# A change to a kernel

A Trainium2 kernel in raw Bass. Each change is traced through the code before it is run; then its result is given, and at the end why.

## The inputs

From the reference program:

~~~python
D_MODEL = 1024
BATCH = 1
SEQ = 256
DEPTH = 1
HEAD_DIM = 64
BRANCH_WIDTH = D_MODEL // 2
N_BRANCHES = 4
N_HEADS = BRANCH_WIDTH // HEAD_DIM
SSM_HEADS = N_HEADS
SSM_GROUPS = 2
SSM_STATE = 128
SSM_CONV = 4
SSM_CHUNK = 256
SSM_BC = SSM_GROUPS * SSM_STATE
SSM_CONV_DIM = BRANCH_WIDTH + 2 * SSM_BC
MOBA_BLOCK = 256
MOBA_TOPK = 3
MOBA_Q_CHUNK = 64
FOX_Q_BLOCK = 128
SWA_WINDOW = 128
SWA_KV_HEADS = 2
REL_BUCKETS = 32
REL_MAX_EXACT = REL_BUCKETS // 2
REL_MAX_DISTANCE = 1024
N_BIAS_HEADS = 2 * N_HEADS
D_FF = 256 * math.ceil(8 * D_MODEL / 3 / 256)
NORM_EPS = 1e-6
SPLIT_SIZES = (
    BRANCH_WIDTH,
    SSM_CONV_DIM,
    SSM_HEADS,
    3 * BRANCH_WIDTH,
    3 * BRANCH_WIDTH,
    N_HEADS,
    BRANCH_WIDTH,
    2 * SWA_KV_HEADS * HEAD_DIM,
    N_BRANCHES * D_MODEL,
)
D_IN_PROJ = sum(SPLIT_SIZES)
SPLIT_POINTS = [int(v) for v in np.cumsum(SPLIT_SIZES)[:-1]]
D_CONV = 1024
CONV_WIDTH = 31
RWKV_HEAD = 64
RWKV_HEADS = D_MODEL // RWKV_HEAD
def setup_inputs(seed=0):
    out = dict(first_inputs(seed))
    for name, value in second_inputs(seed + 1).items():
        if name != "x":
            out[name + "_2"] = value
    return out
def setup_inputs(seed=0):
    import zlib
    import numpy as np
    out = dict(_drawn_inputs(seed))
    spreads = {}
    factors = {'conv_b': 4.322,
     'sinks': 4.054,
     'ada_b_2': 8.0,
     'conv_b_2': 8.0,
     'conv_ln_g_2': 6.812,
     'conv_ln_b_2': 64.0,
     'rwkv_w2_2': 8.0,
     'rwkv_a0_2': 8.0,
     'rwkv_k_k_2': 18.558,
     'rwkv_k_a_2': 6.25,
     'rwkv_gn_g_2': 4.464,
     'rwkv_gn_b_2': 59.559}
    for name, (base, spread) in spreads.items():
        noise = np.random.default_rng([zlib.crc32(name.encode()), seed]).standard_normal(out[name].shape)
        drawn = base * np.exp(spread * noise) if base else spread * noise
        out[name] = jnp.asarray(drawn.astype(out[name].dtype))
    for name, factor in factors.items():
        out[name] = (out[name] * factor).astype(out[name].dtype)
    return out
~~~

## The kernel

This version passes the check below. Parts that the changes do not touch are left out, as marked.

~~~python
import math
from contextlib import ExitStack
import numpy as np
import concourse.bass as bass
from concourse import mybir
F32 = mybir.dt.float32
ACT = mybir.ActivationFunctionType
ALU = mybir.AluOpType
AX = mybir.AxisListType
T = 256
D = 1024
P = 128
# ... lines 13 to 15 left out
HD = 64
NH = W // HD
PAIRS = NH // 2
N_BR = 4
# ... lines 20 to 26 left out
R_PAIRS = D // P
CHUNK = 64
# ... lines 29 to 38 left out
def columns(*fields):
    at, out = 0, {}
# ... lines 41 to 50 left out
CCOL, NCCOL = columns(("ident", P), ("flip", P), ("upper", P), ("ones", P), ("upper2", P),
# ... lines 52 to 56 left out
NFIRST = CCOL["first"]
def shape_constants():
# ... lines 59 to 69 left out
    put("first", (i == t) | (i == t - 1) & (t % 2 == 1))
    for l in range(1, LEVELS):
        n = 1 << l
        at = CCOL["within"] + (l - 1) * CHUNK
        c[:, at:at + CHUNK] = (i == t) | (i // (2 * n) == t // (2 * n)) & (t // n % 2 == 0) & (i // n % 2 == 1)
# ... lines 75 to 85 left out
    gmask = np.zeros((2 * NH, 3 * P))
    gmask[:, dist < 0] = NEG
    gmask[NH:2 * NH, dist >= SWA_WINDOW] = NEG
    put("gmask", gmask)
# ... lines 90 to 97 stand in the diff
    def __init__(self, sem, by=1):
        self.sem, self.by, self.n, self.value = sem, by, 0, {}
    def step(self, name):
        self.n += self.by
        assert self.value.get(name, self.n) == self.n, name
        self.value[name] = self.n
        return self.sem, self.by
    def upto(self, name):
        return self.sem, self.value.get(name, 1)
# ... lines 107 to 112 left out
def build(nc, a, out):
    with ExitStack() as ctx:
# ... lines 115 to 120 left out
        in_slot = [tally(f"loads_into_slot{n}", 16) for n in range(N_SLOTS)]
# ... lines 122 to 134 left out
        bank = [ctx.enter_context(nc.psum_tensor(f"bank{n}", [P, 512], F32)) for n in range(8)]
        slots = sb("slots", P, N_SLOTS, D)
        slot = [slots[:, n, :] for n in range(N_SLOTS)]
        hT = sb("hT", P, KT, T)
# ... lines 139 to 148 left out
        th = sb("th", P, T)
# ... lines 150 to 156 left out
        def view3(ap, n):
            return ap.rearrange("p (a b) -> p a b", b=n)
# ... lines 159 to 167 left out
        def carve(*shape, rows=P):
            n = int(np.prod(shape))
            v = arena[0:rows, used[0]:used[0] + n]
            used[0] += n
            assert used[0] <= ARENA, used[0]
            if len(shape) == 2:
                v = v.rearrange("p (a b) -> p a b", a=shape[0])
            elif len(shape) == 3:
                v = v.rearrange("p (a b c) -> p a b c", a=shape[0], b=shape[1])
            return v
# ... lines 178 to 231 left out
        DOWN = FF_TILES // 2
        LATE = DOWN - 5
        BY_PRODUCT = DOWN - 3
# ... lines 235 to 252 left out
        def tokens(t):
            return slice(t * P, (t + 1) * P)
        def columns_half(h):
            return slice(h * 512, (h + 1) * 512)
# ... lines 257 to 267 left out
        def down_sums(j):
            s = 8 + 2 * (j % 2)
            first = slot[9 if j == DOWN - 1 else s]
            second = late_t[j - LATE] if j >= LATE else slot[s + 1]
            return first[:, 0:512], first[:, 512:], second[:, 0:512], second[:, 512:]
        omu = small[:, 56:81]
        used[0] = 0
        YR, CU, OG, GC, GR = (carve(KT, T) for _ in range(5))
# ... lines 276 to 281 left out
        low = carve(T)
# ... lines 283 to 296 left out
        Nt, Xs, Gs = (carve(CHUNKS, CHUNK) for _ in range(3))
        Zs, Mt, tokV = ([carve(CHUNKS, CHUNK) for _ in range(2)] for _ in range(3))
        RBK, tokBK = ([carve(2 * CHUNKS, CHUNK) for _ in range(2)] for _ in range(2))
        Fs, Sd = carve(HD), carve(HD)
# ... lines 301 to 306 stand in the diff
        bt = [slot[9 + n // 2][:, n % 2 * 512:(n % 2 + 1) * 512].rearrange("p (k n) -> p k n", n=P) for n in range(4)]
        bs = [slot[11][:, 0:512], slot[11][:, 512:], adaA[:, 2 * D:2 * D + 512]]
        def own_gates(j, n):
            at, far = 3 * KT * T + j * T + n * P, KT * T + (P if n == 0 else -P)
            return arena[:, at:at + 2 * far].rearrange("p (a b) -> p a b", a=2)[:, :, 0:P]
# ... lines 312 to 320 left out
        cv2 = hT
        ytok = hT[:, :, :].rearrange("p k n -> p (k n)").rearrange("p (t d) -> p t d", t=TT)
        NW = 17
        BQ, BK, BV, CV, CQ, CK, DQ, XS, ZS = range(9)
        SLICE = (0, 1, 2, 5, 3, 4, 6, 7, 8)
        S = {b + str(hh): (bank[n][:, 0:P], bank[n][:, P:3 * P]) for b, hh, n in (("b", 0, 2), ("b", 1, 6), ("c", 0, 3), ("c", 1, 7), ("d", 0, 4))}
# ... lines 327 to 331 left out
        NR = 9
        R_, K_, V_, VAL, GATE, OGP, ROG, GCP, GRP = range(NR)
        LNSUM, LNVAR = NR, NR + 1
        LAST = R_PAIRS - 1
        NEXT, OWN = (VAL, GATE, K_, R_, V_), (OGP, ROG, GCP, GRP)
        ORDER = [(w, 0) for w in NEXT]
# ... lines 338 to 340 left out
        PLACE = {wq: n for n, wq in enumerate(ORDER)}
        def proj(w, q):
            return half(PLACE[w, q] % 2)
# ... lines 344 to 347 left out
        def gate_sums(i, n):
            free = [gates[:, k:k + 2, :] for k in range(16, 8 * N_BR, 2) if k >= 8 * (i + 1)]
# ... lines 350 to 359 left out
        def cst2_of(name, n=CHUNK, off=0):
            at = CCOL[name] - NFIRST + off
# ... lines 362 to 370 left out
        def flat(tile):
            return tile.rearrange("p c n -> p (c n)")
# ... lines 373 to 400 left out
        def pe_pre(e):
# ... lines 402 to 416 left out
            for n in range(4):
                e.wait_ge(*in_slot[n].upto(f"pre.w{n}"))
                project(e, half(n), slot[n], hT).then_inc(*pe.step(f"bc{n}"))
            e.wait_ge(*in_slot[4].upto("pre.w4"))
            project(e, half(4), slot[4], hT).then_inc(*pe.step("dk"))
# ... lines 422 to 450 left out
        def weigh_two(e, i, one, two):
            def parts(what, hh):
# ... lines 453 to 457 left out
                at = "bc".index(what) * P + hh * HD
# ... lines 459 to 468 left out
        def pe_heads(e, i):
            def gate_pair(n):
                even, odd = GATE_SLOTS[n]
                one, two = gate_banks(i)
                s2, s3, s4 = gate_sums(i, n)
                low, high = hT[:, 0:4, :], hT[:, 4:8, :]
# ... lines 475 to 492 left out
            def qk_pair(b):
                even, odd = QK_SLOTS[b]
                one, two = qk_banks(i)
                s2, s3, s4 = gate_sums(i - 1, "bc".index(b))
                low, high = hT[:, 0:4, :], hT[:, 4:8, :]
# ... lines 498 to 702 left out
        def pe_gate_up(e, n):
            g, u = raw_slots(n)
            one, two = (view3(bank[2 * (n % 2) + b][:, :], P) for b in range(2))
            s1, s2, s3, s4 = weight_sums(n)
            t1, t2, t3, t4 = ht
            low, high = hT[:, 0:4, :], hT[:, 4:8, :]
# ... lines 709 to 713 left out
            quarter_product(e, bank[4 + n % 2][:, 0:P], slot[g][:, 0:512], low[:, :, tokens(0)]).then_inc(*pe.step(f"pa.{n}"))
# ... lines 715 to 717 left out
            quarter_product(e, one[:, 1, :], s2, t2).then_inc(*pe.step(f"p26.{n}"))
# ... lines 719 to 776 left out
        def pe_norm34(e):
# ... lines 778 to 798 left out
            e.wait_ge(*in_slot[VAL].upto("rw%d.0" % VAL))
            half_project(e, proj(VAL, 0), slot[VAL], 0)
            e.wait_ge(*in_slot[GATE].upto("rw%d.0" % GATE))
            half_project(e, proj(GATE, 0), slot[GATE], 0)
            turn_tokens_of(e, "norm4", 6, 1)
            low_rank_half(1).then_inc(*pe.step("lora"))
            half_project(e, proj(VAL, 0), slot[VAL], 1).then_inc(*pe.step(f"p{VAL}.0"))
            half_project(e, proj(GATE, 0), slot[GATE], 1).then_inc(*pe.step(f"p{GATE}.0"))
# ... lines 807 to 823 left out
                    end = e.matmul(out[r, c, :], chunks(src)[r, c, :], by[r, :], start=True, stop=True)
            return end
        def read_out(e, n):
            if n >= 0:
# ... lines 828 to 833 stand in the diff
                    name = {VAL: "hv", GATE: "cth", R_: "own.r", K_: "own.k", V_: "own.v", GCP: "gc", GRP: "gr"}[w]
                    e.wait_ge(*act.upto(f"{name}.{q}"))
        def projection(e, w, q):
            n = PLACE[w, q]
            e.wait_ge(*in_slot[w].upto(f"rw{w}.{q}"))
            read_out(e, n - 2)
            for k in range(KT):
                end = e.matmul(proj(w, q), slot[w][:, k * P:(k + 1) * P], hT[:, k, :], start=k == 0, stop=k == KT - 1)
                if k == KT - 1:
                    end.then_inc(*pe.step(f"p{w}.{q}"))
# ... lines 844 to 849 stand in the diff
            first, second = (slot[w] for w in (GCP, GRP))
            parts = ((one, 0, first[:, 0:512], low[:, :, tokens(0)]), (one, 1, first[:, 512:], high[:, :, tokens(0)]), (one, 2, bs[0], bt[1]),
                     (two, 0, second[:, 0:512], bt[0]), (two, 1, bs[1], bt[2]), (two, 2, bs[2], high[:, :, tokens(1)]), (two, 3, second[:, 512:], bt[3]))
            for n, (out, at, w, rhs) in enumerate(parts):
                if n == 0:
                    e.wait_ge(*in_slot[GCP].upto(f"rw{GCP}.{q}"))
                    read_out(e, PLACE[GCP, q] - 2)
                if n == 2:
                    e.wait_ge(*dve.upto("bt4"))
                    e.wait_ge(*dve.upto(f"bs4.{q}"))
                if n == 3:
                    read_out(e, PLACE[GRP, q] - 2)
                for k in range(4):
                    end = e.matmul(out[:, at, :], w[:, k * P:(k + 1) * P], rhs[:, k, :], start=k == 0, stop=k == 3)
                    if k == 3 and n in (2, 6):
                        end.then_inc(*pe.step(f"b126.{q}" if n == 2 else f"p{GRP}.{q}"))
                    if k % 2:
                        yield
        def layer_sum(e, w, src):
            if w == LNSUM:
                e.wait_ge(*dve.upto(f"taps.{LAST}"))
            else:
                e.wait_ge(*act.upto("ln.sq"))
            read_out(e, PLACE[w, LAST] - 2)
            for k in range(KT):
                end = e.matmul(proj(w, LAST), ones, src[:, k, :], start=k == 0, stop=k == KT - 1)
                if k == KT - 1:
                    end.then_inc(*pe.step("ln.sum" if w == LNSUM else "ln.var"))
                yield
        EARLY = {0: (9, 2), 1: (10, 3), 2: (11, 4), 3: (3, 0), 4: (4, 1)}
        def early_output(e, m):
            s, b = EARLY[m]
            e.wait_ge(*in_slot[s].upto(f"wr{m}"))
            if m == 0:
                e.wait_ge(*dve.upto(f"Z5.{LAST}"))
                e.wait_ge(*dve.upto(f"YR.{LAST - 2}"))
            if m == 1:
                e.wait_ge(*act.upto(f"X4.{LAST}"))
            if m == 2:
                e.wait_ge(*act.upto(f"tok.{LAST}"))
            if m == 3:
                e.wait_ge(*dve.upto("ln.ms"))
                e.wait_ge(*act.upto(f"gr.{LAST}"))
            for k in range(KT - 2):
                e.matmul(half(b), slot[s][:, k * P:(k + 1) * P], YR[:, k, :], start=k == 0, stop=False)
                yield
        def pe_first(e):
            for _ in projection(e, K_, 0):
# ... lines 898 to 901 left out
            low_rank_mm(e, 0).then_inc(*pe.step("low.0"))
            for _ in projection(e, R_, 0):
# ... lines 904 to 910 left out
            for _ in projection(e, V_, 0):
                pass
        def behind(e, j):
# ... lines 914 to 921 stand in the diff
                yield from projection(e, ROG, j)
                yield from layer_sum(e, LNSUM, CU)
                yield from projection(e, GCP, j)
            else:
                yield from layer_sum(e, LNVAR, lnq)
                yield from projection(e, GRP, LAST)
                for m in range(3):
                    yield from early_output(e, m)
        def pe_rwkv(e, j):
            p = j - 1
            levels, chain, more = j < R_PAIRS, j > 0, j < LAST
            steps = behind(e, j)
            gaps = FILL_FIRST if j == 0 else FILL if more else FILL_LAST if levels else FILL_END
# ... lines 935 to 1040 left out
            if more:
                low_rank_mm(e, j + 1).then_inc(*pe.step(f"low.{j + 1}"))
# ... lines 1043 to 1108 left out
        OUT_Z = (6, 7, 8, 1, 9, 10, 11, 3)
        def last_product(e, m, j, c=slice(0, 512)):
            even, odd = mT[:, 2 * j, :], mT[:, 2 * j + 1, :]
            first, second = OUT_Z[2 * j], OUT_Z[2 * j + 1]
# ... lines 1113 to 1141 left out
        CONV_BANKS = [view3(bank[b][:, :], P) for b in (6, 7)]
        def conv_rows(n):
            return mT[:, 2 * n:2 * n + 2, :].rearrange("p a (t b) -> p (a t) b", b=P)
        def conv_pair(e, n):
            (even, _), (odd, _) = OUT_C[2 * n], OUT_C[2 * n + 1]
            one, two = CONV_BANKS
            s2, s3, s4 = cs[n % 2]
            low, high = CU[:, 0:4, :], CU[:, 4:8, :]
# ... lines 1150 to 1322 left out
        def act_squares(e, tag, t, src, rows, at, order=(0, 1)):
# ... lines 1324 to 1362 left out
        def act_norm34(e):
# ... lines 1364 to 1368 left out
            def scaled(t):
                e.wait_ge(*pe.upto(f"norm4.turn{2 * t}"))
                for k in range(4):
                    e.activation(hT[:, k, tokens(t)], turned(4 + 2 * t, k), ACT.Identity, bias=mod[:, k:k + 1],
                                 scale=gsg[:, k:k + 1]).then_inc(*act.step(f"norm4.s{k}.{t}"))
# ... lines 1374 to 1386 left out
        def act_low_rank(e, j):
            e.wait_ge(*pe.upto(f"low.{j}"))
            if j:
                e.wait_ge(*dve.upto(f"R.{j - 1}"))
            e.activation(lw, bank[4][:, 0:T], ACT.Tanh, scale=0.5).then_inc(*act.step(f"lw.tanh.{j}"))
            e.activation(aT, bank[4][:, T:2 * T], ACT.Tanh, bias=a0h[:, j:j + 1], scale=0.5).then_inc(*act.step(f"a.tanh.{j}"))
        def act_decays(e, j):
            e.wait_ge(*pe.upto(f"cw.{j}"))
            if j == 0:
                e.wait_ge(*pool.upto("ex.first"))
            e.activation(en, bank[4][:, 0:T], ACT.Exp, bias=mid[:, 0:1], scale=-1.0).then_inc(*act.step(f"en.{j}"))
            e.activation(eI, chunks(bank[4][:, 0:T]), ACT.Exp, bias=mid[:, 1:2]).then_inc(*act.step(f"ex.{j}"))
            e.activation(eT[:, j * CHUNKS:(j + 1) * CHUNKS], bank[4][:, CHUNK - 1:T:CHUNK], ACT.Exp).then_inc(*act.step(f"eT.{j}"))
        def act_keys(e, j):
            e.wait_ge(*dve.upto(f"sh.k.{j}"))
            e.activation(rn, kT, ACT.Square, scale=PC("k_k", j)).then_inc(*act.step(f"kk.sq.{j}"))
# ... lines 1403 to 1405 left out
        def act_a(e, j):
# ... lines 1407 to 1409 left out
            e.activation(t1, aT, ACT.Identity, bias=oka[:, j:j + 1], scale=kah[:, j:j + 1]).then_inc(*act.step(f"t1.{j}"))
# ... lines 1411 to 1415 left out
        def act_pad(e, n, w, j):
# ... lines 1417 to 1421 left out
            e.activation(pads[n][:, 1:], proj(w, j), ACT.Copy).then_inc(*act.step(f"pad.{n}.{j}"))
            m = j + 8 * "rkv".index(n)
            e.activation(XW[n], proj(w, j), ACT.Copy, scale=omu[:, m:m + 1]).then_inc(*act.step(f"own.{n}.{j}"))
        def act_value(e, q):
# ... lines 1426 to 1428 left out
            e.activation(hv, proj(VAL, q), ACT.Copy, scale=0.5).then_inc(*act.step(f"hv.{q}"))
        def act_gate(e, q):
# ... lines 1431 to 1433 left out
            e.activation(cth, proj(GATE, q), ACT.Tanh, scale=0.5).then_inc(*act.step(f"cth.{q}"))
        def act_output(e, j):
# ... lines 1436 to 1438 left out
            e.activation(Oc, half(6), ACT.Copy).then_inc(*act.step(f"Oc.{j}"))
            e.activation(osq, half(6), ACT.Square, scale=HD ** -0.5).then_inc(*act.step(f"osq.{j}"))
# ... lines 1441 to 1451 left out
        def act_rwkv(e, j):
            p = j - 1
            levels, chain, more, last = j < R_PAIRS, j > 0, j < LAST, j == LAST
            def inverted(l):
                e.wait_ge(*dve.upto(f"Z{l}.{j}"))
                e.activation(all_columns_of(Xs, 0, 2 ** l), columns_of(half(3), 0, 2 ** l), ACT.Copy).then_inc(*act.step(f"X{l}.{j}"))
            def faded(c):
                e.wait_ge(*dve.upto(f"St{c}.{p}"))
                e.activation(Sd, St[:, c - 1, :], ACT.Copy, scale=eT[:, p * CHUNKS + c:p * CHUNKS + c + 1]).then_inc(*act.step(f"Sd{c}.{p}"))
            def half_gate(w, to, name, q):
                e.wait_ge(*pe.upto(f"p{w}.{q}"))
                e.activation(to, proj(w, q), ACT.Tanh, scale=0.5).then_inc(*act.step(f"{name}.{q}"))
            if j == 0:
                act_value(e, 1)
            if levels:
                e.wait_ge(*pe.upto(f"N.{j}"))
                e.activation(Nt, chunks(bank[2][:, 0:T]), ACT.Copy).then_inc(*act.step(f"N.{j}"))
                e.activation(tokV[j % 2], chunks(bank[2][:, T:]), ACT.Copy).then_inc(*act.step(f"tokV.{j}"))
            if j == 0:
                act_gate(e, 1)
            if levels and chain:
                for w, to in (("gc", GC[:, p, :]), ("gr", GR[:, p, :])):
                    e.wait_ge(*dve.upto(f"bq1221.{p}"))
                    e.activation(to, to, ACT.Tanh, scale=0.5).then_inc(*act.step(f"{w}.{p}"))
# ... lines 1476 to 1481 left out
            if more:
# ... lines 1483 to 1487 left out
            if last:
                half_gate(OGP, OG[:, j, :], "og.th", j)
# ... lines 1490 to 1495 left out
            if levels:
                inverted(2)
            if more:
# ... lines 1499 to 1501 left out
            if last:
                half_gate(ROG, rg[j % 3], "rg.th", j)
            if levels:
# ... lines 1505 to 1508 left out
            if more:
                act_kk(e, j + 1)
            if 1 < j < R_PAIRS:
                act_group_norm(e, j - 2)
# ... lines 1513 to 1526 stand in the diff
                e.wait_ge(*dve.upto("ln.c1"))
                e.activation(lnq[:, 4:8, :], CU[:, 4:8, :], ACT.Square).then_inc(*act.step("ln.sq"))
            if levels and chain:
                act_output(e, p)
            if levels:
                if more:
                    e.wait_ge(*pe.upto(f"b126.{j}"))
                    e.activation(GC[:, j, P:], gate_banks_of(j)[0][:, 0, :], ACT.Copy).then_inc(*act.step(f"bp1.{j}"))
                else:
                    half_gate(GCP, GC[:, j, :], "gc", j)
                if more:
                    pass
            else:
                half_gate(GRP, GR[:, LAST, :], "gr", LAST)
                for k in range(4):
                    e.wait_ge(*dve.upto(f"ln.b{k}"))
                    e.activation(cv2[:, k, :], CU[:, k, :], ACT.Tanh, scale=0.5).then_inc(*act.step(f"ln.th{k}"))
                act_output(e, p)
        def act_out(e):
            for k in range(4, KT):
                e.wait_ge(*dve.upto(f"ln.b{k}"))
                e.activation(cv2[:, k, :], CU[:, k, :], ACT.Tanh, scale=0.5).then_inc(*act.step(f"ln.th{k}"))
# ... lines 1549 to 1551 left out
            def deviation(t):
                e.wait_ge(*dve.upto(f"norm5.ms{t}"))
                e.activation(sums[:, 6 + t:7 + t], sums[:, 6 + t:7 + t], ACT.Sqrt, scale=1.0 / D).then_inc(*act.step(f"norm5.sd{t}"))
            for n in range(KT // 2):
                e.wait_ge(*pe.upto(f"c126.{n}"))
                e.activation(conv_rows(n)[:, 1, :], CONV_BANKS[0][:, 0, :], ACT.Copy).then_inc(*act.step(f"cp1.{n}"))
# ... lines 1558 to 1560 left out
            e.activation(uz, bank[DOWN_BANK[1]][:, :], ACT.Copy).then_inc(*act.step("uz"))
# ... lines 1562 to 1570 left out
            e.activation(ytok[:, 1, 512:], ytok[:, 1, 512:], ACT.Copy, scale=sums[:, 9:10]).then_inc(*act.step("y1.1"))
# ... lines 1572 to 1582 left out
        def dve_norm1(e):
# ... lines 1584 to 1596 left out
            for k in range(0, KT, 2):
                e.wait_ge(*pe.upto(f"norm1.turn{k}"))
                e.tensor_scalar(hT[:, k, :], half(k % 4), PC("norm_mix", k), None, ALU.mult).then_inc(*dve.step(f"norm1.h{k}"))
# ... lines 1600 to 1610 left out
        def dve_pre(e):
# ... lines 1612 to 1625 left out
            e.tensor_tensor(v, ps_small, row[:, 0:2 * NH].unsqueeze(1).to_broadcast([P, TT, 2 * NH]), ALU.add).then_inc(*dve.step("sp.v0"))
# ... lines 1627 to 1662 left out
        def dve_heads(e, i):
# ... lines 1664 to 1684 left out
            def weights(hh):
# ... lines 1686 to 1689 left out
                for n, b in enumerate("bcd"):
                    for t in range(TT):
                        at, m = (0, P) if t == 0 else (P + 1, T)
# ... lines 1693 to 1716 left out
            def slice_sums(n):
                even, odd = GATE_SLOTS[n]
                s2, s3, s4 = gate_sums(i, n)
                a11, a12, a21, a22 = (slot[s][:, columns_half(h)] for s in (even, odd) for h in range(2))
# ... lines 1721 to 1748 left out
            def qk_sums(b, i):
                even, odd = QK_SLOTS[b]
                s2, s3, s4 = gate_sums(i - 1, "bc".index(b))
                a11, a12, a21, a22 = (slot[s][:, columns_half(h)] for s in (even, odd) for h in range(2))
# ... lines 1753 to 1976 left out
        def dve_first_sums(e, n):
            q, one = ffq[n % 2], view3(bank[2 * (n % 2)][:, :], P)
# ... lines 1979 to 2071 left out
        def dve_norm34(e):
            dve_block1_rows(e, 0)
            for t in range(TT):
# ... lines 2075 to 2080 left out
                first, last = (2 * t + h for h in order)
# ... lines 2082 to 2116 left out
            e.tensor_tensor(low, padz[:, 0:T], padz[:, 1:], ALU.subtract).then_inc(*dve.step("lora.d"))
# ... lines 2118 to 2122 left out
            e.tensor_copy(AL[HD:P, :], low[HD:P, :]).then_inc(*dve.step("AL"))
# ... lines 2124 to 2184 left out
        def group_norm(e, g):
# ... lines 2186 to 2190 left out
            e.tensor_tensor(YR[:, g, :], Oc, rg[g % 3], ALU.mult).then_inc(*dve.step(f"YR.{g}"))
        def dve_first(e):
# ... lines 2193 to 2208 left out
            quarter_sums(e, bt, "bt", (act.upto("norm4.s3.1"), dve.upto("norm4.s7.1"), pe.upto("lora")))
        def dve_rwkv(e, j):
            p, g = j - 1, j - 2
            levels, chain, more, last, end = j < R_PAIRS, j > 0, j < LAST, j == LAST, j == R_PAIRS
# ... lines 2213 to 2229 left out
            def turned(l):
                if l:
                    e.wait_ge(*pe.upto(f"XZ{l}.{j}"))
                    e.transpose(flat(Zs[j % 2]), half(3)).then_inc(*dve.step(f"Z{l}.{j}"))
                else:
                    e.wait_ge(*pool.upto(f"Z0.{j}"))
                    e.transpose(flat(Xs), flat(Zs[j % 2])).then_inc(*dve.step(f"X0.{j}"))
            def inverted(l):
                e.wait_ge(*pe.upto(f"XZ{l}.{j}"))
# ... lines 2239 to 2248 stand in the diff
                    e.wait_ge(*in_slot[GCP].upto(f"rw{GCP}.{j}"))
                    e.wait_ge(*in_slot[GRP].upto(f"rw{GRP}.{j}"))
                    e.tensor_tensor(bs[1], a11, a21, ALU.subtract).then_inc(*dve.step(f"bs3.{j}"))
                elif k == 1:
                    e.wait_ge(*dve.upto(f"bs3.{j}"))
                    e.tensor_tensor(a21, a21, a22, ALU.add).then_inc(*dve.step(f"bs1.{j}"))
                elif k == 2:
                    e.wait_ge(*dve.upto(f"bs1.{j}"))
                    e.tensor_tensor(bs[0], a21, a11, ALU.subtract).then_inc(*dve.step(f"bs2.{j}"))
                else:
                    e.wait_ge(*dve.upto(f"bs2.{j}"))
                    e.tensor_tensor(bs[2], a12, bs[0], ALU.subtract).then_inc(*dve.step(f"bs4.{j}"))
            def first_quarter(q):
                e.wait_ge(*act.upto(f"bp1.{q}"))
                e.tensor_tensor(own_gates(q, 0), GC[:, q, P:].unsqueeze(1).to_broadcast([P, 2, P]), gate_banks_of(q)[0][:, 1:3, :],
                                ALU.add).then_inc(*dve.step(f"bq11.{q}"))
            def other_quarters(q):
                two = gate_banks_of(q)[1]
                e.wait_ge(*pe.upto(f"p{GRP}.{q}"))
                e.wait_ge(*dve.upto(f"bq11.{q}"))
                e.tensor_tensor(own_gates(q, 1), GR[:, q, P:].unsqueeze(1).to_broadcast([P, 2, P]), two[:, 0:2, :],
# ... lines 2270 to 2276 left out
            if levels and chain:
# ... lines 2278 to 2284 left out
            if levels:
                e.wait_ge(*pe.upto(f"bonus.{j}"))
                e.tensor_tensor(bonus[j % 3], vT, half(5), ALU.mult).then_inc(*dve.step(f"bonus.{j}"))
                taps(e, j, *((14, 16) if not j else (18, 21) if more else (18, 20)))
                turned(0)
                taps(e, j, *((16, 18) if not j else (21, 27) if more else (20, 22)))
# ... lines 2291 to 2294 left out
            if levels:
# ... lines 2296 to 2299 left out
                taps(e, j, 18, 23)
            if levels:
                e.wait_ge(*pe.upto(f"M.{j}"))
# ... lines 2303 to 2310 stand in the diff
                join_taps(e, j)
                conv_input(e, j + 1)
                taps(e, j + 1, 0, 4)
            if end:
# ... lines 2315 to 2319 left out
            if levels:
                grown(2)
            if chain:
                state(2)
# ... lines 2324 to 2333 stand in the diff
                conv_input(e, j + 1)
                taps(e, j + 1, 0, 2)
            elif more:
                taps(e, j + 1, 4, 10)
            if more:
                operand_k(e, j + 1)
            if last:
                taps(e, j, 27, CONV2)
                join_taps(e, j)
                og_silu()
            if end:
                e.wait_ge(*pe.upto("ln.var"))
                e.tensor_scalar(rsc, proj(LNVAR, LAST), 1.0 / D, 1e-5, ALU.mult, ALU.add).then_inc(*dve.step("ln.ms"))
# ... lines 2347 to 2349 left out
            if levels:
# ... lines 2351 to 2356 left out
            if levels:
                e.wait_ge(*pe.upto(f"RBK.{j}"))
                e.tensor_tensor(RBK[j % 2], chunks(bank[5][:, :]), each(cst2_of("up"), 2 * CHUNKS), ALU.mult).then_inc(*dve.step(f"RBK.{j}"))
                turned(3)
            if more:
                shift(e, "r", j + 1)
# ... lines 2363 to 2368 stand in the diff
                e.wait_ge(*dve.upto("ln.rs"))
                layer_scale(e, 0, 4)
                layer_shift(e, 0, 2)
            if chain:
                state(3)
            if levels:
                grown(4)
            if chain:
                forced(3)
# ... lines 2378 to 2385 stand in the diff
                if not chain:
                    taps(e, j + 1, 6, 10)
            if 1 < j < R_PAIRS:
                group_norm_scale(e, g)
            if last:
                e.wait_ge(*pe.upto("ln.sum"))
                e.tensor_scalar(t1, proj(LNSUM, LAST), 1.0 / D, None, ALU.mult).then_inc(*dve.step("ln.mean"))
            if end:
                layer_shift(e, 2, 4)
                layer_scale(e, 4, 7)
            if chain:
                solved(3)
            if levels:
# ... lines 2399 to 2405 stand in the diff
                e.tensor_tensor(CU[:, 4:8, :], CU[:, 4:8, :], t1.unsqueeze(1).to_broadcast([P, 4, T]), ALU.subtract).then_inc(*dve.step("ln.c1"))
# ... lines 2407 to 2412 stand in the diff
            if end:
                layer_scale(e, 7, 8)
                layer_shift(e, 4, 8)
# ... lines 2416 to 2419 left out
        def conv_slice_sum(e, n, k):
            (even, _), (odd, _) = OUT_C[2 * n], OUT_C[2 * n + 1]
            s2, s3, s4 = cs[n % 2]
            a11, a12, a21, a22 = (slot[s][:, columns_half(h)] for s in (even, odd) for h in range(2))
            if k == 0:
# ... lines 2425 to 2428 left out
                e.tensor_tensor(s3, a11, a21, ALU.subtract).then_inc(*dve.step(f"cs3.{n}"))
            elif k == 1:
                e.wait_ge(*dve.upto(f"cs3.{n}"))
                e.tensor_tensor(a21, a21, a22, ALU.add).then_inc(*dve.step(f"cs1.{n}"))
            elif k == 2:
                e.wait_ge(*dve.upto(f"cs1.{n}"))
                e.tensor_tensor(s2, a21, a11, ALU.subtract).then_inc(*dve.step(f"cs2.{n}"))
            else:
                e.wait_ge(*dve.upto(f"cs2.{n}"))
                e.tensor_tensor(s4, a12, s2, ALU.subtract).then_inc(*dve.step(f"cs4.{n}"))
# ... lines 2439 to 2447 left out
        def layer_gate(e, lo, hi):
            for k in range(lo, hi):
                e.wait_ge(*act.upto(f"ln.th{k}"))
                e.scalar_tensor_tensor(out=CU[:, k, :], in0=cv2[:, k, :], scalar=1.0, in1=CU[:, k, :], op0=ALU.add, op1=ALU.mult).then_inc(*dve.step(f"ln.si{k}"))
            for k in range(lo, hi):
                e.wait_ge(*dve.upto(f"ln.si{k}"))
                e.tensor_tensor(CU[:, k, :], CU[:, k, :], OG[:, k, :], ALU.mult).then_inc(*dve.step(f"ln.y{k}"))
        def dve_out(e):
            def conv_out(n):
# ... lines 2457 to 2459 left out
                e.tensor_tensor(q[:, 1:3, :], q[:, 3:4, :].to_broadcast([P, 2, P]), two[:, 0:2, :], ALU.add).then_inc(*dve.step(f"cu43.{n}"))
# ... lines 2461 to 2660 left out
            e.tensor_tensor(Zs[j % 2], Nt, each(cst2_of("first")), ALU.mult).then_inc(*pool.step(f"Z0.{j}"))
# ... lines 2662 to 2664 left out
        def pool_last(e):
            for j in range(KT // 2):
                s, even, odd = mz[j], mT[:, 2 * j, :], mT[:, 2 * j + 1, :]
                first, second = OUT_Z[2 * j], OUT_Z[2 * j + 1]
# ... lines 2669 to 2675 left out
            for j in range(KT // 2):
                first, second = OUT_Z[2 * j], OUT_Z[2 * j + 1]
# ... lines 2678 to 2698 left out
        def load(e, n, src, name, rows=P, width=D):
            to = slot[n][0:rows, 0:width]
# ... lines 2701 to 2716 left out
        def sp_heads(e, i):
# ... lines 2718 to 2730 left out
            def head_load(n, i):
                last = {BQ: "qb", BK: "kb", CQ: "qc", CK: "kc", DQ: "g5734.1", BV: "vbc", CV: "vbc", XS: "g5734.3", ZS: "g5734.3"}
                first = {BQ: "bc0", BK: "bc1", BV: "bc2", CV: "bc3", CQ: "dk"}
# ... lines 2734 to 2737 left out
                elif n in first:
                    e.wait_ge(*pe.upto(first[n]))
# ... lines 2740 to 2742 left out
                for hh, r in enumerate(HEAD_ROWS):
                    src = a["w_heads"][(i // 2 + 2 * hh) * NW + SLICE[DQ], :, :]
                    e.dma_start(view3(slot[DQ], P)[:, :, r], view3(src, P)[:, :, HEAD_ROWS[i % 2]]).then_inc(
# ... lines 2746 to 2749 left out
            more = i < PAIRS - 1
# ... lines 2751 to 2794 left out
        def sp_mix(e):
            free = {0: f"q5734.b.{PAIRS - 1}", 1: f"q5734.b.{PAIRS - 1}", 2: f"vbc.{PAIRS - 1}", 3: f"vbc.{PAIRS - 1}"}
            for m in range(KT):
                for b in BRANCHES:
                    e.wait_ge(*pe.upto(f"br{b}.{m - 1}" if m else free[b]))
# ... lines 2800 to 2804 left out
        def sp_block2_constants(e, n):
            if n == 4:
                e.dma_start(grow, a["g_final"].to_broadcast([P, D])).then_inc(*in_g.step("g"))
# ... lines 2808 to 2823 left out
        def sp_ffn(e):
            free = (f"br0.{KT - 1}", f"br1.{KT - 1}", f"br2.{KT - 1}", f"br3.{KT - 1}")
            for n in range(FF_TILES):
                for h, what in enumerate("gu"):
# ... lines 2828 to 2832 left out
                    else:
                        e.wait_ge(*pe.upto(free[s] if n < PLAIN else f"u{n - 4}" if n < 4 + PLAIN else f"p5734.{n - 4}"))
                    load(e, s, a["w_gu"][2 * n + h, :, :], f"w{what}{n}")
                sp_block2_constants(e, n)
            for j in range(DOWN):
                e.wait_ge(*pe.upto(f"p5734.{FF_TILES - 4 + j}" if j < 4 else f"down{3 if j == DOWN - 1 else j - 4}"))
                for h, (to, loads) in enumerate(down_rows(j)):
                    e.dma_start(to, a["w_down"][(2 * j + h) * P:(2 * j + h + 1) * P, :]).then_inc(*loads.step(f"wd{2 * j + h}"))
                if j == DOWN - 2:
                    e.wait_ge(*pe.upto(f"down{LATE - 1}"))
                    load(e, N_SLOTS - 1, a["w_lora"], "wlora")
        def sp_rwkv(e):
            free = {R_: f"down{LATE}", K_: f"down{LATE}", VAL: f"down{BY_PRODUCT - 1}", V_: f"down{BY_PRODUCT - 1}",
# ... lines 2846 to 2853 stand in the diff
                load(e, w, a["w_rwkv"][j * NR + w, :, :], f"rw{w}.{j}")
            for w in (R_, K_, VAL, V_, GATE, ROG, GRP, OGP, GCP):
                load_projection(w, 0)
            for w in NEXT:
                load_projection(w, 1)
            for j in range(1, R_PAIRS):
                if j < LAST:
# ... lines 2861 to 2864 left out
        def sp_out(e):
# ... lines 2866 to 2869 left out
            e.wait_ge(*pe.upto(f"p{GRP}.{LAST - 1}"))
            for m in range(3):
                load_rwkv(m, EARLY[m][0])
            e.wait_ge(*pe.upto(f"p{VAL}.{LAST}"))
            load_rwkv(3, EARLY[3][0])
            e.wait_ge(*pe.upto(f"p{GATE}.{LAST}"))
            load_rwkv(4, EARLY[4][0])
            for m, before in enumerate((K_, R_, V_, OGP, ROG, GCP, GRP)):
                e.wait_ge(*pe.upto(f"p{before}.{LAST}"))
# ... lines 2879 to 2884 left out
            for k, before in enumerate(("c5734.2", "c5734.2", "c5734.3", "c5734.3", "r0", "r1", "r2", "r3")):
                e.wait_ge(*pe.upto(before))
                load(e, OUT_Z[k], a["w_out2"][:, :, k * P:(k + 1) * P].rearrange("n p c -> p n c"), f"wz{k}")
            for name, by in (("y0.0", dve), ("y0.1", dve), ("y1.1", act), ("y1.0", dve)):
                t, h = int(name[1]), int(name[3])
                e.wait_ge(*by.upto(name))
                e.dma_start(out[t * P:(t + 1) * P, columns_half(h)], ytok[:, t, columns_half(h)]).then_inc(*to_out.step(name))
# ... lines 2892 to 2989 left out
~~~

## The check

Each version is built for the chip and then run in the instruction-level simulator with its race detector on. The run must end, and the outputs must be finite and agree with the reference within bounds. A version can fail by a data race, a semaphore race, a deadlock, NaN or inf, wrong values, a read of memory that it has not written, or a refusal by the build. The simulator fills memory that was never written with NaN and refuses most reads of bytes that still belong to an earlier tile.

## Change 1, to the kernel above

~~~diff
--- before.py
+++ after.py
@@ -90,8 +90,8 @@
     put("cmask", np.where(r + q > P - 1, -NEG, 0.0))
     put("mid", np.tile(np.array([[-MID, MID, 64e-5]]), (P, 1)))
     return c
-FILL = (0, 12, 11, 12, 11, 13, 13)
-FILL_FIRST = (14, 9, 9, 10, 10, 10, 10)
+FILL = (0, 11, 11, 11, 11, 12, 12)
+FILL_FIRST = (13, 9, 9, 9, 9, 9, 10)
 FILL_LAST = (0, 6, 5, 5, 5, 5, 6)
 FILL_END = (0, 3, 3, 2, 3, 3, 3, 3, 3, 3, 3, 3, 2)
 class Tally:
@@ -301,6 +301,8 @@
         Us, St = carve(CHUNKS, HD), carve(CHUNKS - 1, HD)
         bonus, rg = ([carve(T) for _ in range(3)] for _ in range(2))
         Oc, osq, grs, hv, cth = (carve(T) for _ in range(5))
+        oraw = carve(4, P)
+        osum = [carve(512) for _ in range(3)]
         rT, kT, vT = (XW[n] for n in "rkv")
         eE, eI = ex[:, :, 0:CHUNK], ex[:, :, 1:]
         mid = cst[:, CCOL["mid"]:CCOL["mid"] + 3]
@@ -828,6 +830,8 @@
                 w, q = ORDER[n]
                 if w in (GCP, GRP) and q < LAST:
                     e.wait_ge(*dve.upto(f"bq11.{q}" if w == GCP else f"bq1221.{q}"))
+                elif w in (OGP, ROG) and q < LAST:
+                    e.wait_ge(*dve.upto(f"oq11.{q}" if w == OGP else f"oq1221.{q}"))
                 elif w in (OGP, ROG, LNSUM, LNVAR):
                     e.wait_ge(*dve.upto({OGP: f"og.{q}", ROG: f"rg.{q}", LNSUM: "ln.mean", LNVAR: "ln.ms"}[w]))
                 else:
@@ -844,6 +848,29 @@
                 yield
         def gate_banks_of(q):
             return [view3(bank[PLACE[w, q] % 2][:, :], P) for w in (GCP, GRP)]
+        def output_banks_of(q):
+            return [view3(bank[PLACE[w, q] % 2][:, :], P) for w in (OGP, ROG)]
+        def own_output_pair(e, q):
+            one, two = output_banks_of(q)
+            low, high = hT[:, 0:4, :], hT[:, 4:8, :]
+            first, second = (slot[w] for w in (OGP, ROG))
+            parts = ((one, 0, first[:, 0:512], low[:, :, tokens(0)]), (one, 1, first[:, 512:], high[:, :, tokens(0)]), (one, 2, osum[0], bt[1]),
+                     (two, 0, second[:, 0:512], bt[0]), (two, 1, osum[1], bt[2]), (two, 2, osum[2], high[:, :, tokens(1)]), (two, 3, second[:, 512:], bt[3]))
+            for n, (out, at, w, rhs) in enumerate(parts):
+                if n == 0:
+                    e.wait_ge(*in_slot[OGP].upto(f"rw{OGP}.{q}"))
+                    read_out(e, PLACE[OGP, q] - 2)
+                if n == 2:
+                    e.wait_ge(*dve.upto("bt4"))
+                    e.wait_ge(*dve.upto(f"os4.{q}"))
+                if n == 3:
+                    read_out(e, PLACE[ROG, q] - 2)
+                for k in range(4):
+                    end = e.matmul(out[:, at, :], w[:, k * P:(k + 1) * P], rhs[:, k, :], start=k == 0, stop=k == 3)
+                    if k == 3 and n in (2, 6):
+                        end.then_inc(*pe.step(f"o126.{q}" if n == 2 else f"p{ROG}.{q}"))
+                    if k % 2:
+                        yield
         def own_gate_pair(e, q):
             one, two = gate_banks_of(q)
             low, high = hT[:, 0:4, :], hT[:, 4:8, :]
@@ -914,8 +941,7 @@
             if j < LAST:
                 for w in NEXT:
                     yield from projection(e, w, j + 1)
-                for w in (OGP, ROG):
-                    yield from projection(e, w, j)
+                yield from own_output_pair(e, j)
                 yield from own_gate_pair(e, j)
             elif j == LAST:
                 yield from projection(e, OGP, j)
@@ -1513,14 +1539,16 @@
             if more:
                 if j:
                     act_pad(e, "v", V_, j + 1)
-                half_gate(OGP, OG[:, j, :], "og.th", j)
+                e.wait_ge(*pe.upto(f"o126.{j}"))
+                e.activation(oraw[:, 1, :], output_banks_of(j)[0][:, 0, :], ACT.Copy).then_inc(*act.step(f"op1.{j}"))
             if levels:
                 inverted(4)
-            if more:
-                half_gate(ROG, rg[j % 3], "rg.th", j)
-            if levels:
                 e.wait_ge(*pe.upto(f"tok.{j}"))
                 e.activation(tokBK[j % 2], chunks(bank[4][:, :]), ACT.Copy).then_inc(*act.step(f"tok.{j}"))
+            if more:
+                for n, (to, name) in enumerate(((OG[:, j, :], "og.th"), (rg[j % 3], "rg.th"))):
+                    e.wait_ge(*dve.upto(f"oq1221.{j}"))
+                    e.activation(to, flat(oraw[:, 2 * n:2 * n + 2, :]), ACT.Tanh, scale=0.5).then_inc(*act.step(f"{name}.{j}"))
             if last:
                 e.wait_ge(*pool.upto("ln.c0"))
                 e.activation(lnq[:, 0:4, :], CU[:, 0:4, :], ACT.Square).then_inc(*act.step("ln.sq0"))
@@ -2239,10 +2267,40 @@
                 e.tensor_copy(all_columns_of(Zs[j % 2], 1, 2 ** l), joined(2, 2 ** l)).then_inc(*dve.step(f"Z{l}.{j}"))
             def og_silu():
                 e.wait_ge(*act.upto(f"og.th.{j}"))
-                e.scalar_tensor_tensor(out=OG[:, j, :], in0=OG[:, j, :], scalar=1.0, in1=proj(OGP, j), op0=ALU.add, op1=ALU.mult).then_inc(*dve.step(f"og.{j}"))
+                raw = flat(oraw[:, 0:2, :]) if more else proj(OGP, j)
+                e.scalar_tensor_tensor(out=OG[:, j, :], in0=OG[:, j, :], scalar=1.0, in1=raw, op0=ALU.add, op1=ALU.mult).then_inc(*dve.step(f"og.{j}"))
             def rg_silu():
                 e.wait_ge(*act.upto(f"rg.th.{j}"))
-                e.scalar_tensor_tensor(out=rg[j % 3], in0=rg[j % 3], scalar=1.0, in1=proj(ROG, j), op0=ALU.add, op1=ALU.mult).then_inc(*dve.step(f"rg.{j}"))
+                raw = flat(oraw[:, 2:4, :]) if more else proj(ROG, j)
+                e.scalar_tensor_tensor(out=rg[j % 3], in0=rg[j % 3], scalar=1.0, in1=raw, op0=ALU.add, op1=ALU.mult).then_inc(*dve.step(f"rg.{j}"))
+            def output_sum(k):
+                a11, a12, a21, a22 = (slot[s][:, columns_half(h)] for s in (OGP, ROG) for h in range(2))
+                if k == 0:
+                    e.wait_ge(*in_slot[OGP].upto(f"rw{OGP}.{j}"))
+                    e.wait_ge(*in_slot[ROG].upto(f"rw{ROG}.{j}"))
+                    e.tensor_tensor(osum[1], a11, a21, ALU.subtract).then_inc(*dve.step(f"os3.{j}"))
+                elif k == 1:
+                    e.wait_ge(*dve.upto(f"os3.{j}"))
+                    e.tensor_tensor(a21, a21, a22, ALU.add).then_inc(*dve.step(f"os1.{j}"))
+                elif k == 2:
+                    e.wait_ge(*dve.upto(f"os1.{j}"))
+                    e.tensor_tensor(osum[0], a21, a11, ALU.subtract).then_inc(*dve.step(f"os2.{j}"))
+                else:
+                    e.wait_ge(*dve.upto(f"os2.{j}"))
+                    e.tensor_tensor(osum[2], a12, osum[0], ALU.subtract).then_inc(*dve.step(f"os4.{j}"))
+            def first_output_sums():
+                e.wait_ge(*act.upto(f"op1.{j}"))
+                e.tensor_tensor(oraw[:, 0:4:3, :], oraw[:, 1:2, :].to_broadcast([P, 2, P]), output_banks_of(j)[0][:, 1:3, :],
+                                ALU.add).then_inc(*dve.step(f"oq11.{j}"))
+            def other_output_sums():
+                two = output_banks_of(j)[1]
+                e.wait_ge(*pe.upto(f"p{ROG}.{j}"))
+                e.wait_ge(*dve.upto(f"oq11.{j}"))
+                e.tensor_tensor(oraw[:, 1:3, :], oraw[:, 3:4, :].to_broadcast([P, 2, P]), two[:, 0:2, :], ALU.add).then_inc(*dve.step(f"ou43.{j}"))
+                e.wait_ge(*dve.upto(f"ou43.{j}"))
+                e.tensor_tensor(oraw[:, 3, :], oraw[:, 2, :], two[:, 0, :], ALU.add).then_inc(*dve.step(f"oq22.{j}"))
+                e.wait_ge(*dve.upto(f"oq22.{j}"))
+                e.tensor_tensor(oraw[:, 1:3, :], oraw[:, 1:3, :], two[:, 2:4, :], ALU.add).then_inc(*dve.step(f"oq1221.{j}"))
             def slice_sum(k):
                 a11, a12, a21, a22 = (slot[s][:, columns_half(h)] for s in (GCP, GRP) for h in range(2))
                 if k == 0:
@@ -2303,8 +2361,9 @@
                 e.tensor_tensor(Mt[j % 2], chunks(bank[6][:, T:]), each(cst2_of("st")), ALU.mult).then_inc(*dve.step(f"M.{j}"))
                 turned(1)
             if more:
-                slice_sum(0)
+                output_sum(0)
                 dve_decays(e, j + 1)
+                output_sum(1)
             if levels:
                 taps(e, j, *((23, 28) if not j else (27, CONV2) if more else (22, 27)))
             if j and more:
@@ -2324,10 +2383,10 @@
             if levels:
                 turned(2)
             if more:
-                slice_sum(1)
-                slice_sum(2)
+                output_sum(2)
                 shift(e, "k", j + 1)
                 operand_kp(e, j + 1)
+                output_sum(3)
             if j == 0:
                 taps(e, j, 28, CONV2)
                 join_taps(e, j)
@@ -2363,6 +2422,8 @@
                 bonus_keys(e, j + 1)
                 taps(e, j + 1, *((10, 13) if j else (2, 6)))
                 kk_lengths(e, j + 1)
+                slice_sum(0)
+                slice_sum(1)
             if last:
                 rg_silu()
             if end:
@@ -2378,8 +2439,9 @@
             if levels:
                 turned(4)
             if more:
+                first_output_sums()
+                slice_sum(2)
                 slice_sum(3)
-                og_silu()
                 operand_b(e, j + 1)
                 shift(e, "v", j + 1)
                 operand_a(e, j + 1)
@@ -2399,7 +2461,7 @@
                 grown(5)
                 inverted(5)
             if more:
-                rg_silu()
+                other_output_sums()
                 operand_r(e, j + 1)
             if last:
                 e.wait_ge(*dve.upto("ln.mean"))
@@ -2407,6 +2469,8 @@
             if 1 < j < R_PAIRS:
                 group_norm(e, g)
             if more:
+                og_silu()
+                rg_silu()
                 taps(e, j + 1, 13 if chain else 10, 18)
             if more:
                 first_quarter(j)
@@ -2846,8 +2910,9 @@
                     GATE: "down.p1", ROG: "down.p1", GRP: "down.p5", OGP: "down.p3", GCP: "down.p3"}
             summed = {R_: LATE, K_: LATE, VAL: BY_PRODUCT - 1, V_: BY_PRODUCT - 1, GATE: BY_PRODUCT, ROG: DOWN - 2,
                       OGP: BY_PRODUCT, GCP: DOWN - 2}
+            DONE_BY = {GCP: GRP, OGP: ROG}
             def load_projection(w, j):
-                e.wait_ge(*pe.upto(f"p{GRP if w == GCP else w}.{j - 1}" if j else free[w]))
+                e.wait_ge(*pe.upto(f"p{DONE_BY.get(w, w)}.{j - 1}" if j else free[w]))
                 if j == 0 and w in summed:
                     e.wait_ge(*dve.upto(f"wt3.{summed[w]}"))
                     e.wait_ge(*dve.upto(f"wt4.{summed[w]}"))
~~~

### Trace

1. Hunks in order.
- FILL and FILL_FIRST: gap counts for the PE filler generator.
- Carves `oraw` [P,4,128] and `osum` 3×[P,512] from the arena: 2048 fp32, 8 KiB per partition.
- `read_out`: for OGP/ROG with q<LAST it waits `oq11`/`oq1221`.
- PE: `own_output_pair` replaces two projections; slots OGP, ROG; banks 0/1; pe steps `o126.q`, `p{ROG}.q`.
- ACT: `op1` copies a PSUM column block to `oraw`; tanh moves after `tok` and reads `oraw`.
- DVE: `output_sum`, `first_output_sums`, `other_output_sums`; silu reads `oraw`; several calls move.
- SP: the OGP reload waits on ROG's step.

2. Does the generator still issue everything within the gaps? A projection yields 8 times, once per k. The new pair has 7 parts of 4 matmuls, yielding on odd k, so 14. The total is 5·8+14+14 = 68. FILL sums 0+11·4+12·2 = 68, FILL_FIRST 13+9·5+10 = 68. The last `p{GRP}` increment precedes yield 68, so the last gap reaches it. The old total was 56+14 = 70 against 72. This closes exactly.

3. Is the product right? Call the blocks A11, A12 = halves of slot OGP, A21, A22 = halves of ROG; B11, B21 = low, high at tokens 0; B12, B22 at tokens 1. `output_sum` gives osum[1]=A11−A21, in place a21=A21+A22=S1, osum[0]=S1−A11=S2, osum[2]=A12−S2=S4. Bank one holds A11B11, A12B21, S2·bt1. Bank two holds S1·bt0, S3·bt2, S4·B22, A22·bt3.
- `op1` puts P1 in oraw[1].
- `oraw[:, 0:4:3, :]` selects indices 0 and 3: oraw0 = P1+P2 = C11, oraw3 = P1+P6 = U2.
- `ou43`: oraw1 = U2+S1T1, oraw2 = U2+S3T3. `oq22`: oraw3 = oraw2+two[0] = C22. `oq1221`: oraw1 += S4B22 = C12, oraw2 += two[3] = C21.
The operand order matches the gate pair's `parts`, whose bt set is the same. `flat(oraw[:,0:2])` is then OGP's [tokens 0, tokens 1], and `2:4` is ROG's. Values agree.

4. Operand legality. Each DVE add has one PSUM input and one SBUF input, or two SBUF inputs starting at partition 0; outputs are fp32. Matmul outputs are 128 fp32 columns inside one bank. Groups in a bank open and finish one after another, so the `start` clear of the other columns' bits, which per the Trainium skill's PSUM page clears bits and not data, harms no partial sum.

5. PSUM banks. Within one pair, do engines meet? `op1` reads bank one after `o126.j`, when PE has moved to bank two. `first_output_sums` reads bank one after `op1.j`. PE next writes bank one at GCP part 0, and `read_out(PLACE[GCP,q]-2)`, with OGP two places earlier as OWN suggests, waits `oq11.q`. GRP part 3 waits `oq1221.q`, the last reader of bank two. Before the pair, places −2 are R_ and V_, waited through `own.r` and `own.v`. The middle of ORDER is left out; the old read-out lines need this same order. No conflict shows.

6. `oraw` reuse from j to j+1. Can `op1.j+1` overwrite oraw[1] while `og.j` reads it? `op1.j+1` waits `o126.j+1`; PE passed `dve.upto(f"os4.{q}")` for j+1 first; DVE issues os4.j+1 after both silu steps of j, and its count includes theirs. Ordered. ACT's tanh read of j against `oq11.j+1`'s write: `og_silu` and `rg_silu` wait `og.th.j` and `rg.th.j` earlier on DVE. Ordered. Writes inside: `ou43` waits oq11, `oq22` waits ou43, `oq1221` waits oq22. Every reader's source is waited.

7. `osum` and slot reuse. os3.j waits on both loads; `load_projection` for OGP and ROG at j waits `p{ROG}.{j-1}`, the end of all seven parts of j−1, including the reads of osum. So no write precedes PE's last read. In-place S1 on slot ROG is read by part 3, after the part-2 wait on os4. For OGP at LAST, no sum is taken and `projection(OGP, LAST)` reads freshly loaded weights.

8. Removed step: `p{OGP}.q` no longer exists for q<LAST, and `upto` would fall back to 1 without complaint. Who still waits on it? `DONE_BY` redirects the load; `half_gate(OGP...)` runs only under `last`; `sp_out` uses LAST, which still takes `projection`. Printed code leaves no other. SP's lines 2861 to 2864 and pool's are unprinted.

9. Deadlock, loop j in the middle. Cumulative FILL: 0, 11, 22, 33, 44, 56, 68. Part 2 of output starts at step 45, gap 5, and needs os4.j, which DVE issues after `turned(2)`, `shift k` and `operand_kp`. K of j+1 finishes at step 24, gap 3. ACT's `op1` waits at the place where `half_gate(OGP)` waited; that event was step 48 in gap 5 of the old table (46 to 59), and o126 is now step 46, also gap 5. So X4 is held no later in gap terms. GCP starts at step 55, gap 5, waiting oq11.j, after `turned(4)`; the old start, step 57, gap 5, waited `og.j`, also after `turned(4)`. GRP's part 3 at step 61, gap 6, waits oq1221 after `inverted(5)`; the old step 63 was in gap 6 waiting `rg.j` at the same spot. bs4 is needed at step 59, gap 6; formerly step 61, gap 6.

10. First trip, j=0: cumulative 13, 22, 31, 40, 49, 58, 68. o126 at step 46 lies in gap 4, as old step 48 did (42 to 52). R finishes at step 32, now gap 3 instead of gap 2. Could ACT's pad of r block an ACT step that PE needs before gap 3? For j>0 R already finishes in gap 3 (22 to 33, before 23 to 35). ACT's pad lines for j=0 are left out, so this rests unproved, but V ended in gap 3 then and does now. GCP part 2 is later than before (gap 6, not 5), which loosens the wait on bs4.

11. ACT blocked at `og.th` until oq1221.j: does DVE before that point need something ACT issues afterwards? After it come `act_output(p)` and `bp1.j`. `first_quarter`, which needs bp1, comes after the silu pair. `first_output_sums` needs op1, `shift v` needs own.v and inverted(5) needs PE; the first two precede on ACT, and `tok` now precedes the tanh too. `group_norm(g)` concerns j−2, whose output was taken in the trip before. No cycle. For rg[j%3], the last reader YR.{j−3} was issued on DVE in trip j−1, before oq1221.j.

12. Space: 8 KiB more in the arena, with `assert used[0] <= ARENA`. ARENA and most carves are left out, so no total can be formed. Whether other phases' data overlies those bytes is likewise unprinted; the first write, os3.0, comes after block 1's down products feed hT.

13. Weighing: the printed lines close arithmetic, banks, reuse and waits. The riskiest new access is `op1` overwriting oraw[1] across trips, closed by `e.wait_ge(*dve.upto(f"os4.{q}"))`. Remaining doubt is the arena limit and the unprinted PE gap positions at j=0. The forecast is that the version passes.

Verdict before the run: it passes the check (chance of passing: 82 in 100).

### Result

The version passed the check. It also gave the right result on a Trainium2 chip.

## Why change 1 passed

A near version failed with a data race:

~~~text
RaceCondition: Single-core race (core 0)
WRITE(slots) without proper synchronization with prior op READ(slots) which is DVE instruction #958, but this WRITE is only synchronized with DVE instructions through #956. The current op is SDMA packets on HWDGE queue of SP (qSPDynamicHW) engines 0,1,2,3,4,5,6,7,8,9,10,11,12,13,14,15 (#254 on engine 0).
Prior Instruction I-9064 : DVE TensorTensor wait:S[steps_done_by_dve]>=897 out=[dt.float32@arena_set+29032:[[30800, 128], [1, 512]]] in=[dt.float32@slots_set+6144:[[12288, 128], [1, 512]], dt.float32@slots_set+5120:[[12288, 128], [1, 512]]] op=AluOpType.subtract  update:S[steps_done_by_dve]++1
[cut]
~~~

From that version to this one:

~~~diff
--- before.py
+++ after.py
@@ -2911,6 +2911,7 @@
             summed = {R_: LATE, K_: LATE, VAL: BY_PRODUCT - 1, V_: BY_PRODUCT - 1, GATE: BY_PRODUCT, ROG: DOWN - 2,
                       OGP: BY_PRODUCT, GCP: DOWN - 2}
+            DONE_BY = {GCP: GRP, OGP: ROG}
             def load_projection(w, j):
-                e.wait_ge(*pe.upto(f"p{GRP if w == GCP else w}.{j - 1}" if j else free[w]))
+                e.wait_ge(*pe.upto(f"p{DONE_BY.get(w, w)}.{j - 1}" if j else free[w]))
                 if j == 0 and w in summed:
                     e.wait_ge(*dve.upto(f"wt3.{summed[w]}"))
~~~

The most exposed access is the reload of slot OGP. DVE now reads that slot as `a11` and `a12` in `output_sum`, and PE reads it in `own_output_pair`. For q < LAST the new pair no longer steps `p{OGP}.q`; its end is `p{ROG}.{q}`. `upto` returns `self.value.get(name, 1)`, so a wait on the missing name would ask PE's semaphore for only 1.

`DONE_BY = {GCP: GRP, OGP: ROG}` redirects the wait to ROG's step. PE reaches that step only after `e.wait_ge(*dve.upto(f"os4.{q}"))`, so it also covers DVE's reads.

The near version keeps `GRP if w == GCP else w`. Its message shows an SP DMA write into `slots` against DVE #958, a subtract reading float offsets 6144 and 5120. With 1024 floats a slot these are the first halves of slots 6 and 5, ROG and OGP, which is the `os2` line `e.tensor_tensor(osum[0], a21, a11, ALU.subtract)`. The write is ordered only through #956. The message does not say which slot the DMA writes; it is OGP, since the two wait lines differ only for `w == OGP` and ROG's reload still waits on its own step. The deciding rule, the default of 1, comes from the code. The race was not run on a chip.

The trace in hindsight. The forecast was right. Steps 7 and 8 decided it: step 8 saw that `p{OGP}.q` no longer exists for q < LAST and that `upto` falls back to 1, and step 7 closed the reload on `p{ROG}.{j-1}`. Step 13 ranked the `op1` overwrite as riskiest instead. The recount agrees: 5·8+14+14 = 68 yields, both gap tables sum to 68, the old ones to 72 against 70, and the new carves take 2048 floats, 8 KiB. Step 5 rested on the unprinted middle of `ORDER`, step 8 on unprinted SP and pool lines, step 10 on unprinted ACT lines for j = 0, and step 12 on `ARENA` and the other carves. The pass settles those doubts for the checked run.

To carry over. When a change moves or drops a named semaphore step, follow every wait on the old name, slot reloads included; with a lookup that defaults to 1, a missing name silently becomes almost no wait.
